# A change to a kernel

A Trainium2 kernel in raw Bass. Each change is traced through the code before it is run; then its result is given, and at the end why.

## The inputs

From the reference program:

~~~python
D_MODEL = 1024
BATCH = 1
SEQ = 128
DEPTH = 2
DEC_BATCH = 1
DEC_SEQ = 512
PAST_LEN = 128
GRID_W = 64
CHUNK = 128
N_MIXERS = 2
N_A = (DEPTH + 1) // 2
N_B = DEPTH // 2
A_HEADS = 4
A_DV = D_MODEL // A_HEADS
A_DK = A_DV // 2
A_IN = 2 * A_HEADS * A_DK + 2 * A_HEADS * A_DV + 4 * A_HEADS
A_FBIAS_LO = 3.0
A_FBIAS_HI = 6.0
B_HEADS = 8
B_DK = D_MODEL // B_HEADS
B_DV = 2 * D_MODEL // B_HEADS
B_IN = 2 * B_HEADS * B_DK + 2 * B_HEADS * B_DV
B_DECAY_BASE = 5.0
ROPE_BASE = 10000.0
D_FF = ((8 * D_MODEL // 3 + 127) // 128) * 128
CONV_W = 3
EPS = 1e-6
kernel_name = 'hybrid_mlstm_retention_diffusion_step'
F32 = jnp.float32
_drawn_inputs = setup_inputs
def setup_inputs(seed: int = 0) -> dict:
    key = jax.random.key(seed)
    ks = jax.random.split(key, 32)
    nrm = lambda k, shape, s: jax.random.normal(k, shape, F32) * s
    f_bias = jnp.linspace(A_FBIAS_LO, A_FBIAS_HI, A_HEADS, dtype=F32)
    b_gate = nrm(ks[10], (N_A, 4, A_HEADS), 0.1)
    b_gate = b_gate.at[:, 1].add(f_bias).at[:, 3].add(f_bias)
    decay = B_DECAY_BASE + jnp.arange(B_HEADS, dtype=F32) + nrm(ks[14], (N_B, 2, B_HEADS), 0.1)
    return {
        'x_prompt': nrm(ks[0], (BATCH, SEQ, D_MODEL), 1.0),
        'x_sample': nrm(ks[1], (DEC_BATCH, DEC_SEQ, D_MODEL), 1.0),
        'state_mlstm_C': nrm(ks[2], (DEC_BATCH, N_A, 2, A_HEADS, A_DK, A_DV), 0.5),
        'state_mlstm_n': nrm(ks[3], (DEC_BATCH, N_A, 2, A_HEADS, A_DK), 0.5),
        'state_mlstm_m': nrm(ks[4], (DEC_BATCH, N_A, 2, A_HEADS), 1.0),
        'state_ret_S': nrm(ks[5], (DEC_BATCH, N_B, 2, B_HEADS, B_DK, B_DV), 1.0),
        'c': nrm(ks[6], (DEC_BATCH, D_MODEL), 1.0),
        'c_ctx': nrm(ks[7], (D_MODEL,), 1.0),
        'norm_gain': 1.0 + nrm(ks[8], (DEPTH, 4, D_MODEL), 0.02),
        'ada_w': nrm(ks[9], (DEPTH, D_MODEL, 6 * D_MODEL), 0.5 * D_MODEL ** -0.5),
        'ada_b': nrm(ks[11], (DEPTH, 6 * D_MODEL), 0.1),
        'ml_w_in': nrm(ks[12], (N_A, D_MODEL, A_IN), D_MODEL ** -0.5),
        'ml_b_gate': b_gate,
        'ml_norm': 1.0 + nrm(ks[13], (N_A, A_HEADS, A_DV), 0.02),
        'ml_w_out': nrm(ks[15], (N_A, A_HEADS * A_DV, D_MODEL), (A_HEADS * A_DV) ** -0.5),
        'ret_w_in': nrm(ks[16], (N_B, D_MODEL, B_IN), D_MODEL ** -0.5),
        'ret_decay': decay,
        'ret_norm': 1.0 + nrm(ks[17], (N_B, B_HEADS, B_DV), 0.02),
        'ret_w_out': nrm(ks[18], (N_B, B_HEADS * B_DV, D_MODEL), (B_HEADS * B_DV) ** -0.5),
        'ffn_w_up': nrm(ks[19], (DEPTH, D_MODEL, 2 * D_FF), D_MODEL ** -0.5),
        'ffn_conv': nrm(ks[20], (DEPTH, CONV_W, 2 * D_FF), 0.5),
        'ffn_conv_b': nrm(ks[21], (DEPTH, 2 * D_FF), 0.02),
        'ffn_w_down': nrm(ks[22], (DEPTH, D_FF, D_MODEL), D_FF ** -0.5),
    }
def setup_inputs(seed=0):
    import zlib
    import numpy as np
    out = dict(_drawn_inputs(seed))
    spreads = {}
    factors = {'ml_norm': 7.803, 'ret_norm': 8.0, 'ffn_conv_b': 4.188}
    for name, (base, spread) in spreads.items():
        noise = np.random.default_rng([zlib.crc32(name.encode()), seed]).standard_normal(out[name].shape)
        drawn = base * np.exp(spread * noise) if base else spread * noise
        out[name] = __import__('jax').numpy.asarray(drawn.astype(out[name].dtype))
    for name, factor in factors.items():
        out[name] = (out[name] * factor).astype(out[name].dtype)
    return out
~~~

## The kernel

This version passes the check below. Parts that the changes do not touch are left out, as marked.

~~~python
from contextlib import ExitStack, contextmanager
import math
import numpy as np
import concourse.bass as bass
from concourse import mybir
F32 = mybir.dt.float32
F32R = mybir.dt.float32r
ACT = mybir.ActivationFunctionType
ALU = mybir.AluOpType
ds = bass.ds
P = 128
D_MODEL = 1024
KT = D_MODEL // P
PROMPT = 128
SAMPLE = 512
TOK = PROMPT + SAMPLE
HALF = TOK // 2
CH = TOK // P
GRID_W = 64
DEPTH = 2
D_FF = 2816
FT = D_FF // P
HALVES = (FT // 2 + 1, FT // 2 - 1)
A_HEADS, B_HEADS = 4, 8
DK, DV = 128, 256
EPS = 1e-6
SLOTS = 4
UNIT = 2048
MASKED = -1e30
COL_GAIN = 0
# ... lines 31 to 34 left out
COL_ADAB = 128
COL_CONV = 256
COL_CONVB = 256 + DEPTH * 3 * 2 * FT
COLS = 5 * P
class Tally:
    def __init__(self):
        self.n, self.turn, self.per = 0, None, 0
    def now(self, back=0):
        n = self.n - back
        return n if self.turn is None else self.turn * self.per + n
    def add(self, k=1):
        self.n += k
        return self.now()
@contextmanager
def loop(eng, turns, **per_turn):
    starts = {}
    with eng.Fori(0, turns) as i:
        for name, (tally, per) in per_turn.items():
            starts[name] = tally.n
            tally.turn, tally.per = i, per
        yield i
    for name, (tally, per) in per_turn.items():
        assert tally.n - starts[name] == per, (name, tally.n - starts[name], per)
        tally.n = starts[name] + per * turns
        tally.turn = None
def hybrid_step(nc, x_prompt, x_sample, st_C, st_n, st_m, st_S, c_lat, c_ctx, norm_gain, ada_w, ada_b,
# ... lines 61 to 63 left out
    with ExitStack() as ctx:
        def sb(name, shape, stack=ctx, dt=F32):
            return stack.enter_context(nc.sbuf_tensor(name, shape, dt))
        def sem(name):
# ... lines 68 to 85 stand in the diff
        def mb(name, shape):
            return sb(name, shape, mixer)
# ... lines 88 to 100 left out
        ml_mem = ExitStack()
# ... lines 102 to 108 stand in the diff
        rf = sb("rf", [64, TOK], ml_mem)
        rA = sb("rA", [64, TOK], ml_mem)
        rM = sb("rM", [64, TOK + 1], ml_mem)
        bcol = sb("bcol", [P, CH, 64], ml_mem)
        eqcol = sb("eqcol", [P, CH, 64], ml_mem)
# ... lines 114 to 118 left out
        Cout = sb("Cout", [P, 2, DV + 1], ml_mem)
        dn = sb("dn", [P, 2], ml_mem)
# ... lines 121 to 127 stand in the diff
        Dm = sb("Dm", [P, B_HEADS, P], ret_mem)
# ... lines 129 to 143 stand in the diff
        io_mem = ExitStack()
        for s in range(2, SLOTS):
# ... lines 146 to 150 left out
        PJ = ctx.enter_context(nc.psum_tensor("PJ", [P, 2, 2, 512], F32))
        AT = ctx.enter_context(nc.psum_tensor("AT", [P, 4, 512], F32))
# ... lines 153 to 159 stand in the diff
        pj_free = [sem("pj_free0"), sem("pj_free1")]
# ... lines 161 to 167 stand in the diff
        scaled_ready, u_ready, y_scaled, x_added = sem("scaled_ready"), sem("u_ready"), sem("y_scaled"), sem("x_added")
        conv_begun, gelu_ready, act_ready = sem("conv_begun"), sem("gelu_ready"), sem("act_ready")
        rope_ready, swap_in = sem("rope_ready"), sem("swap_in")
        score_full, p_ready, kz_ready, qz_ready = sem("score_full"), sem("p_ready"), sem("kz_ready"), sem("qz_ready")
        state_in, ds_full, st_ready, state_out = sem("state_in"), sem("ds_full"), sem("st_ready"), sem("state_out")
        ret_state_in = sem("ret_state_in")
# ... lines 174 to 177 left out
        rowT_full, bc_full, arg_ready, exp_ready, bcol_ready = (sem("rowT_full"), sem("bc_full"), sem("arg_ready"),
                                                                sem("exp_ready"), sem("bcol_ready"))
# ... lines 180 to 184 left out
        HV = [A_HEADS * DV, B_HEADS * DV]
        w_in = [ml_w_in, ret_w_in]
        w_out = [ml_w_out, ret_w_out]
        OUT_TILES = [2, 1]
# ... lines 189 to 194 stand in the diff
        @block.sync
        def _(sp):
            uses = [Tally() for _ in range(SLOTS)]
            def load(slot, src, k, width, outputs):
                if uses[slot].turn is not None or uses[slot].n > 0:
                    sp.wait_ge(made[slot], uses[slot].now())
                dst = ring[slot][:, 0:k * width].rearrange("p (k m) -> p k m", k=k)
                sp.dma_start(dst, src.rearrange("(k p) m -> p k m", p=P)).then_inc(ring_full[slot], 16)
                uses[slot].add(outputs)
            def per(*outputs):
                return {f"s{s}": (uses[s], n) for s, n in enumerate(outputs)}
            splits = [Tally(), Tally()]
            def load_ffn(kind, layer, slot, n, first, up, down):
                if kind == "up":
                    dst = ring[slot][:, :].rearrange("p (b k m) -> p b k m", k=KT, b=2)
                    for b in range(2):
                        sp.dma_start(dst[:, b, :, :], up[:, ds(n * P + (first * P + b * D_FF), P)].rearrange(
                            "(k p) m -> p k m", p=P)).then_inc(ring_full[slot], 16)
                else:
                    half = HALVES[int(first > 0)] // 2
                    dst = ring[slot][:, 0:2 * half * P].rearrange("p (b k m) -> p b k m", k=half, b=2)
                    for b in range(2):
# ... lines 217 to 228 stand in the diff
                    load(1, w[0, :, ds(g * 256 + hk, 256)], KT, 256, 2)
                    load(2, w[0, :, ds(g * 512 + 2 * hk, 256)], KT, 256, CH)
# ... lines 231 to 233 left out
                n, tiles = OUT_UNITS[layer], OUT_TILES[layer]
# ... lines 235 to 238 left out
                for kind, turns, first in FFN:
                    start = kind == "up" and first == 0
                    if start:
# ... lines 242 to 247 stand in the diff
                            load_ffn(kind, layer, s, i * 2 + (s + 2 * start), first, up, down)
                for s in range(2):
# ... lines 250 to 255 stand in the diff
                             ).then_inc(out_done, 16)
            sp.wait_ge(out_done, 16 * CH)
            sp.wait_ge(state_out, 16 * (4 * A_HEADS + 2 * B_HEADS))
# ... lines 259 to 265 stand in the diff
                stn.add()
                pool.wait_ge(sum_zero, stn.now())
# ... lines 268 to 274 left out
            def step_sum(k):
# ... lines 276 to 285 stand in the diff
            pool.dma_start(rows[0:64, 0, :], norm_gain.rearrange("l w (t m) -> (l w t) m", m=P)).then_inc(rows_in, 16)
# ... lines 287 to 298 left out
            for layer in range(DEPTH):
# ... lines 300 to 342 left out
                else:
# ... lines 344 to 350 left out
                    with loop(pool, GROUPS[1], ropn=(ropn, 1), hd=(hd, 2)) as g:
                        pool.wait_ge(rope_ready, ropn.add())
                        for hh in range(2):
                            pool.wait_ge(hn_ready, hd.add() - 1)
                            for d in range(2):
                                pool.tensor_tensor(
                                    qz[d][:, :, :], qk[:, hh, PROMPT:TOK].rearrange("p (c l) -> p c l", l=P),
# ... lines 358 to 367 stand in the diff
            free, actn, own = [Tally(), Tally()], Tally(), Tally()
# ... lines 369 to 381 stand in the diff
                sqn.add()
                a.activation(sq[:, k % 2, :], src, ACT.Square).then_inc(sq_ready, 1)
            def high_weights(s):
# ... lines 385 to 407 stand in the diff
                free[(pjn.n - 1) % 2].add()
# ... lines 409 to 414 left out
            def per(*outputs):
                return {f"o{s}": (outs[s], n) for s, n in enumerate(outputs)}
# ... lines 417 to 427 left out
            for grp, col in ((0, COL_CCTX), (1, COL_C)):
                a.activation(silu_c[:, :, grp:grp + 1], cols[:, col:col + KT].unsqueeze(2), ACT.Silu).then_inc(silu_ready, 1)
            a.wait_ge(pj_free[0], 3)
# ... lines 431 to 444 stand in the diff
                    a.activation(ri[:, :].rearrange("p (b t) -> p b t", b=2), PJ[0:64, s, :, 0:HALF], ACT.Identity,
                                 bias=gbias[:, 0:1]).then_inc(pj_free[s], 1)
                    s = pj_turned()
                    a.activation(rf[:, :].rearrange("p (b t) -> p b t", b=2), PJ[0:64, s, :, 0:HALF], ACT.Identity,
                                 bias=gbias[:, 1:2]).then_inc(pj_free[s], 1)
# ... lines 450 to 458 stand in the diff
                    a.activation(dcy[:, 1, :], dcy[:, 0, :], ACT.Exp, scale=-ln2).then_inc(ret_exp, 1)
# ... lines 460 to 490 left out
                def head_std():
                    hd.add()
                    a.wait_ge(var_ready, hd.now())
                    a.activation(hstd[:, :], mv[:, :, 1], ACT.Sqrt, bias=eps[:, 0:1]).then_inc(hstd_ready, 1)
# ... lines 495 to 500 stand in the diff
                            a.activation(W[:, :, :, :].rearrange("p d c l -> p (d c l)"),
                                         W[:, :, :, :].rearrange("p d c l -> p (d c l)"), ACT.Exp)
                            for d in range(2):
                                bc = chunks(2 * d)
                                for c in range(1, CH):
                                    a.activation(winter[:, d, c - 1, :], bc[:, c, :], ACT.Exp,
                                                 bias=bound[:, d, 1, c:c + 1])
# ... lines 508 to 528 left out
                else:
                    scn_h, stg, onn = Tally(), Tally(), Tally()
                    scn_h.n, stg.n = A_HEADS, A_HEADS
                    with loop(a, GROUPS[1], pjn=(pjn, 18), f0=(free[0], 9), f1=(free[1], 9), **per(4, 4, CH, CH),
                              gate=(gaten, 2), hd=(hd, 2), sc=(scn_h, 2), stg=(stg, 2)) as g:
                        evac_qkv()
                        for hh in range(2):
# ... lines 536 to 549 left out
                            for d in range(2):
                                a.dma_start(new_S[0, 0, d, ds(g * 2 + hh, 1)].rearrange("a k v -> (a k) v"),
                                            Sout[:, d, :]).then_inc(state_out, 16)
# ... lines 553 to 556 left out
                for s in range(OUT_UNITS[layer]):
# ... lines 558 to 564 stand in the diff
                        a.activation(conv[:, b, :].rearrange("p (b t) -> p b t", b=2), PJ[:, s, :, 0:HALF],
                                     ACT.Identity, scale=cols[:, ds(t + (COL_CONV + (layer * 3 + 1) * 2 * FT + b * FT), 1)],
                                     bias=cols[:, ds(t + (COL_CONVB + layer * 2 * FT + b * FT), 1)]).then_inc(conv_begun, 1)
# ... lines 568 to 573 stand in the diff
                    a.wait_ge(act_ready, actn.add())
# ... lines 575 to 582 left out
                for kind, turns, first in FFN:
                    out_per = 2 if kind == "up" else 1
                    tallies = dict(pjn=(pjn, 2 * out_per), f0=(free[0], out_per), f1=(free[1], out_per),
                                   o0=(outs[0], out_per), o1=(outs[1], out_per), l0=(landed[0], 2), l1=(landed[1], 2))
# ... lines 587 to 593 stand in the diff
                            for j in range(2):
# ... lines 595 to 606 left out
        def _(v):
# ... lines 608 to 611 left out
            def link(ins):
                ins.then_inc(dve_own, 1)
                v.wait_ge(dve_own, own.add())
# ... lines 615 to 622 left out
            def per(*outputs):
# ... lines 624 to 630 stand in the diff
                v.tensor_tensor(w_low[s][:, :], ring[s][:, :], w_high[s][:, :].bitcast(F32), ALU.subtract
                                ).then_inc(l_split[s], 1)
            def scale_tiles(src, factor, signal):
                for k in range(KT):
                    for grp, (lo, hi) in enumerate(((0, PROMPT), (PROMPT, TOK))):
# ... lines 636 to 641 stand in the diff
                        s = pj(slot)
                        v.tensor_copy(uT[:, ds(i * len(slots) + k, 1), :].rearrange("p a (b t) -> p (a b) t", b=2),
                                      PJ[:, s, :, 0:HALF]).then_inc(pj_free[s], 1)
            v.memset(eps[:, :], EPS)
            s = pj_turned()
            v.tensor_copy(cols[:, :], PJ[:, s, :, :].rearrange("p b n -> p (b n)")[:, 0:COLS]).then_inc(pj_free[s], 1)
            for c in range(CH):
                s = pj_turned()
# ... lines 650 to 670 stand in the diff
                    pjn.add(2)
# ... lines 672 to 674 left out
                    v.scalar_tensor_tensor(rt[:, :], rf[:, :], -1.0, rf[:, :], ALU.mult, ALU.max).then_inc(rowf_ready, 1)
# ... lines 676 to 694 left out
                    for r in (0, 32):
# ... lines 696 to 701 stand in the diff
                else:
                    B = B_HEADS
                    v.wait_ge(ret_exp, 1)
                    v.tensor_scalar(dcy[:, 2, :], dcy[:, 1, :], -1.0, 1.0, ALU.mult, ALU.add).then_inc(ret_arg, 1)
# ... lines 706 to 882 left out
                def taps(t, b):
# ... lines 884 to 888 left out
                    for tap in (0, 2):
# ... lines 890 to 895 left out
                        if tap == 0:
                            link(ins)
# ... lines 898 to 905 stand in the diff
                    v.tensor_tensor(conv[:, 1, :], conv[:, 0, :], conv[:, 1, :], ALU.mult).then_inc(prod_ready, 1)
                    v.wait_ge(acth_ready, gen.now())
                    at = ds(tile, 1)
                    v.tensor_tensor(act_low[:, at, :], conv[:, 1:2, :], act_high[:, at, :].bitcast(F32), ALU.subtract
                                    ).then_inc(act_ready, 1)
                def down_tile(m, slot, half):
                    s = pj(slot)
                    y = uT[:, ds(m, 1), :].rearrange("p a (b t) -> p (a b) t", b=2)
                    if half == 0:
                        v.tensor_copy(y, PJ[:, s, :, 0:HALF]).then_inc(pj_free[s], 1)
                    else:
# ... lines 917 to 922 stand in the diff
                            outs[s].add(2 * turns)
# ... lines 924 to 931 stand in the diff
                                  h1=(highs[1], 1)) as i:
# ... lines 933 to 935 left out
                        if last:
                            low_weights(1)
                            for j in range(2):
# ... lines 939 to 946 stand in the diff
        @block.tensor
        def _(pe):
            full = [Tally() for _ in range(SLOTS)]
            pjn, free = Tally(), [Tally(), Tally()]
            stn, un, hrn, rown, splits = Tally(), Tally(), Tally(), Tally(), [Tally(), Tally()]
            scn, stc, qzn, hnn, ron = (Tally() for _ in range(5))
            def per(*uses):
                return {f"s{s}": (full[s], n) for s, n in enumerate(uses)}
            def unit(slot, dmas=1):
                full[slot].add(dmas)
                pe.wait_ge(ring_full[slot], full[slot].now() * 16)
            def emptied():
                for s in range(2):
                    pe.wait_ge(pj_free[s], free[s].now())
# ... lines 961 to 971 left out
                return ins
# ... lines 973 to 981 stand in the diff
            for n in range(5):
# ... lines 983 to 985 left out
            for c in range(CH):
                s = pj_slot()
# ... lines 988 to 1010 stand in the diff
                    pe.wait_ge(ml_in, 16 * 11)
                    for kind in range(2):
                        s = pj_slot()
                        for k in range(KT):
                            for b in range(2):
# ... lines 1016 to 1022 stand in the diff
                    ins.then_inc(rowT_full, 1)
                    pe.wait_ge(bcol_ready, 2)
# ... lines 1025 to 1060 left out
                            ins = pe.transpose(chunks(2 * vh)[:, c, :], hn[:, c, vh * P:(vh + 1) * P], ident)
                    ins.then_inc(ht_full, 1)
# ... lines 1063 to 1068 stand in the diff
                            for d in range(2):
                                sel = mlc[0:64, (2 + 4 * d + h) * P:(3 + 4 * d + h) * P]
# ... lines 1071 to 1145 left out
                with loop(pe, 2, pjn=(pjn, 4), f0=(free[0], 2), f1=(free[1], 2), **per(*[int(s < n) for s in range(4)])):
                    for j in range(n):
                        unit(j)
                        w = ring[j][:, 0:kts * tiles * P].rearrange("p (k m) -> p k m", k=kts)
                        for m in range(tiles):
                            s = pj_slot()
# ... lines 1152 to 1158 stand in the diff
                    def w(part, k):
# ... lines 1160 to 1166 left out
                for kind, turns, first in FFN:
# ... lines 1168 to 1170 left out
                    with loop(pe, turns, pjn=(pjn, 2 * out_per), f0=(free[0], out_per), f1=(free[1], out_per),
                              sp0=(splits[0], 1), sp1=(splits[1], 1)):
                        for j in range(2):
                            pe.wait_ge(l_split[j], splits[j].add())
                            for b in range(out_per):
# ... lines 1176 to 1180 left out
                                ins.then_inc(made[j], 1)
# ... lines 1182 to 1187 stand in the diff
                s = c % 2
# ... lines 1189 to 1196 left out
_OUTS = [(1, PROMPT, D_MODEL), (1, SAMPLE, D_MODEL), (1, 1, 2, A_HEADS, DK, DV), (1, 1, 2, A_HEADS, DK),
# ... lines 1198 to 1204 stand in the diff
    ml[:, P:2 * P] = np.where(s >= l, 0.0, MASKED)
    for d in range(2):
        for h in range(A_HEADS):
            at = (2 + 4 * d + h) * P
# ... lines 1209 to 1221 left out
        for part, sign in enumerate((-1.0, 1.0)):
# ... lines 1223 to 1240 left out
~~~

## The check

Each version is built for the chip and then run in the instruction-level simulator with its race detector on. The run must end, and the outputs must be finite and agree with the reference within bounds. A version can fail by a data race, a semaphore race, a deadlock, NaN or inf, wrong values, a read of memory that it has not written, or a refusal by the build. The simulator fills memory that was never written with NaN and refuses most reads of bytes that still belong to an earlier tile.

## Change 1, to the kernel above

~~~diff
--- before.py
+++ after.py
@@ -68,18 +68,20 @@
             return ctx.enter_context(nc.semaphore(name))
         xT = sb("xT", [P, KT, TOK])
         uT = sb("uT", [P, KT, TOK])
-        common = sb("common", [P, 2 * P])
+        common = sb("common", [P, 3 * P])
         cols = sb("cols", [P, COLS])
         silu_c = sb("silu_c", [P, KT, 2])
-        mod = sb("mod", [P, 48, 2])
+        mod = sb("mod", [P, DEPTH, 48, 2])
         pre_a = sb("pre_a", [P, 2, KT, 2])
         post_a = sb("post_a", [P, 2, KT, 2])
         sq = sb("sq", [P, 2, TOK])
         sqsum = sb("sqsum", [P, TOK])
-        rstd = sb("rstd", [P, TOK])
+        tok_rstd = sb("tok_rstd", [P, CH])
+        diag = sb("diag", [P, CH, P])
+        ada_rows = sb("ada_rows", [2, SLOTS, 256])
         eps = sb("eps", [P, 1])
         wait_here = sb("wait_here", [P, 1])
-        ident, mean_w = common[:, 0:P], common[:, P:2 * P]
+        ident, mean_w, ones = common[:, 0:P], common[:, P:P + 1], common[:, 2 * P:3 * P]
         ring = [sb(f"ring{s}", [P, UNIT]) for s in range(2)]
         mixer = ExitStack()
         ring += [sb(f"ring{s}", [P, UNIT], mixer) for s in range(2, SLOTS)]
@@ -102,7 +104,6 @@
         mlc = hT[:, 8:10, :].rearrange("p a t -> p (a t)")
         wg = hT[:, 10:12, :].rearrange("p a t -> p (a t)")[:, 0:KT * 128].rearrange("p (k b r) -> p k b r", k=KT, b=2)
         rone, rt = hT[0:64, 12, :], hT[0:64, 13, :]
-        ada_rows = sb("ada_rows", [2, SLOTS, 256], ml_mem)
         gbias = sb("gbias", [64, 2], ml_mem)
         m0col = sb("m0col", [64, 1], ml_mem)
         ri = sb("ri", [64, TOK], ml_mem)
@@ -121,7 +122,6 @@
         ml_mem.close()
         ret_mem = ExitStack()
         rope = sb("rope", [P, 2 * SAMPLE], ret_mem)
-        swapped = sb("swapped", [P, 4, SAMPLE], ret_mem)
         dcy = sb("dcy", [P, 6, 16], ret_mem)
         zcol = sb("zcol", [P, 2, B_HEADS], ret_mem)
         cdcol = sb("cdcol", [P, 2, B_HEADS], ret_mem)
@@ -129,15 +129,16 @@
         XI = sb("XI", [P, 2, B_HEADS, P], ret_mem)
         Pm = sb("Pm", [P, CH, P], ret_mem)
         Sst = sb("Sst", [P, 2, 4, DV], ret_mem)
+        swapped = Sst[:, :, :, :].rearrange("p d s v -> p (d s v)").rearrange("p (q t) -> p q t", t=SAMPLE)
         Sout = sb("Sout", [P, 2, DV], ret_mem)
         ret_mem.close()
         mixer.close()
         ffn_mem = ExitStack()
+        act_high = sb("act_high", [P, HALVES[0], TOK], ffn_mem, F32R)
         w_high = [sb(f"w_high{s}", [P, UNIT], ffn_mem, F32R) for s in range(2)]
         w_low = [sb(f"w_low{s}", [P, UNIT], ffn_mem, F32R) for s in range(2)]
         u_high = sb("u_high", [P, KT, TOK], ffn_mem, F32R)
         u_low = sb("u_low", [P, KT, TOK], ffn_mem, F32R)
-        act_high = sb("act_high", [P, HALVES[0], TOK], ffn_mem, F32R)
         act_low = sb("act_low", [P, HALVES[0], TOK], ffn_mem, F32R)
         conv = sq
         ffn_mem.close()
@@ -153,7 +154,8 @@
         ATf = AT[:, :, :].rearrange("p b n -> p (b n)")
         def chunks(bank):
             return ATf[:, bank * 512:bank * 512 + TOK].rearrange("p (c l) -> p c l", l=P)
-        stat = AT[:, 2:4, 0:HALF]
+        mean_sq = ATf[:, 1536 + 256:1536 + 256 + CH]
+        rstd = ATf[:, 1024:1024 + TOK]
         ring_full = [sem(f"ring_full{s}") for s in range(SLOTS)]
         made = [sem(f"made{s}") for s in range(SLOTS)]
         turned = sem("turned")
@@ -161,7 +163,8 @@
         const_in, rows_in, x_in, rows_zero = sem("const_in"), sem("rows_in"), sem("x_in"), sem("rows_zero")
         h_split, l_split = [sem("h_split0"), sem("h_split1")], [sem("l_split0"), sem("l_split1")]
         uh_ready, ul_ready, acth_ready, ada_row = sem("uh_ready"), sem("ul_ready"), sem("acth_ready"), sem("ada_row")
-        prod_ready, ada_done = sem("prod_ready"), sem("ada_done")
+        prod_ready, ada_done, mod_ready = sem("prod_ready"), sem("ada_done"), sem("mod_ready")
+        diag_ready, rstd_full = sem("diag_ready"), sem("rstd_full")
         silu_ready, out_ready = sem("silu_ready"), sem("out_ready")
         sq_ready, sq_added, stat_full = sem("sq_ready"), sem("sq_added"), sem("stat_full")
         std_ready, rstd_ready, sum_zero = sem("std_ready"), sem("rstd_ready"), sem("sum_zero")
@@ -189,6 +192,8 @@
         OUT_UNITS = [2, 4]
         EVACS_BEFORE_ML = 4
         EVACS_BEFORE_RET = EVACS_BEFORE_ML + 9 * GROUPS[0] + KT // 2 + FT + KT
+        ADA_START, ADA_NORM, ADA_ROWS = (0, 0, (0, 1, 2, 3), 2), (0, 8, (0, 1, 2, 3), 2), (0, 16, (0, 1, 2, 3), 2)
+        ADA_POST, ADA_PRE, ADA_NEXT = (1, 0, (2, 3), 4), (1, 8, (2, 3), 4), (1, 16, (2, 3), 4)
         FFN = (("up", HALVES[0] // 2, 0), ("down", KT // 2, 0), ("up", HALVES[1] // 2, HALVES[0]),
                ("down", KT // 2, HALVES[0]))
         block = ctx.enter_context(nc.Block())
@@ -217,12 +222,18 @@
                         lo = (first + b * half) * P
                         sp.dma_start(dst[:, b, :, :], down[lo:lo + half * P, ds(n * P, P)].rearrange(
                             "(k p) m -> p k m", p=P)).then_inc(ring_full[slot], 16)
+            def load_ada(part):
+                layer, first, slots, turns = part
+                n = len(slots)
+                with loop(sp, turns, **per(*[int(s in slots) for s in range(SLOTS)])) as i:
+                    for j, s in enumerate(slots):
+                        load(s, ada_w[layer, :, ds((i * n + (first + j)) * 256, 256)], KT, 256, 1)
+            for j in range(SLOTS):
+                load(j, ada_w[0, :, j * 256:(j + 1) * 256], KT, 256, 1)
+            load_ada((0, 4, (0, 1, 2, 3), 1))
+            load_ada(ADA_NORM)
+            load_ada(ADA_ROWS)
             for layer in range(DEPTH):
-                for j in range(4):
-                    load(j, ada_w[layer, :, j * 256:(j + 1) * 256], KT, 256, 1)
-                with loop(sp, 5, **per(1, 1, 1, 1)) as i:
-                    for j in range(4):
-                        load(j, ada_w[layer, :, ds((i * 4 + (4 + j)) * 256, 256)], KT, 256, 1)
                 hk, hv, w = HK[layer], HV[layer], w_in[layer]
                 with loop(sp, GROUPS[layer], **per(4, 4, CH, CH)) as g:
                     load(0, w[0, :, ds(g * 256, 256)], KT, 256, 2)
@@ -242,6 +253,9 @@
                         for s in range(2):
                             sp.wait_ge(made[s], uses[s].now())
                             load_ffn(kind, layer, s, s, first, up, down)
+                        if layer == 0:
+                            load_ada(ADA_POST)
+                            load_ada(ADA_PRE)
                     with loop(sp, turns - start, sp0=(splits[0], 1), sp1=(splits[1], 1)) as i:
                         for s in range(2):
                             sp.wait_ge(l_split[s], splits[s].add())
@@ -250,6 +264,8 @@
                     splits[s].add()
                     uses[s].add(HALVES[0] + HALVES[1] + KT)
                     sp.wait_ge(made[s], uses[s].now())
+                if layer == 0:
+                    load_ada(ADA_NEXT)
             for c in range(CH):
                 sp.wait_ge(out_ready, c + 1)
                 sp.dma_start(y_prompt[0] if c == 0 else y_sample[0, (c - 1) * P:c * P, :], xin[:, c, :]
@@ -259,7 +275,7 @@
             sp.wait_ge(m_out, 32)
         @block.gpsimd
         def _(pool):
-            sqn, yn, stn, hd = Tally(), Tally(), Tally(), Tally()
+            sqn, stn, hd = Tally(), Tally(), Tally()
             def norm_sums(turns, per):
                 pool.wait_ge(stat_full, stn.now())
                 pool.memset(sqsum[:, :], 0.0).then_inc(sum_zero, 1)
@@ -276,10 +292,6 @@
                 pool.wait_ge(sq_ready, sqn.add())
                 pool.wait_ge(sq_added, sqn.now(1))
                 pool.tensor_tensor(sqsum[:, :], sqsum[:, :], sq[:, k % 2, :], ALU.add).then_inc(sq_added, 1)
-            def residual():
-                for k in range(KT):
-                    pool.wait_ge(y_scaled, yn.add())
-                    pool.tensor_tensor(xT[:, k, :], xT[:, k, :], uT[:, k, :], ALU.add).then_inc(x_added, 1)
             pool.memset(rows[:, :, :], 0.0).then_inc(rows_zero, 1)
             pool.wait_ge(rows_zero, 1)
             pool.dma_start(common[:, :], k_common).then_inc(const_in, 16)
@@ -358,10 +370,8 @@
                                     XI[:, d, ds(g * 2 + hh, 1), :].to_broadcast([P, CH - 1, P]),
                                     ALU.mult).then_inc(qz_ready, 1)
                 norm_sums(2, 4)
-                residual()
                 norm_sums(KT, None)
                 norm_sums(KT // 2, 2)
-                residual()
         @block.scalar
         def _(a):
             pjn, sqn, stn, addn, scn, xan = Tally(), Tally(), Tally(), Tally(), Tally(), Tally()
@@ -369,13 +379,13 @@
             gaten, hd, turnn, prodn = Tally(), Tally(), Tally(), Tally()
             outs = [Tally() for _ in range(SLOTS)]
             landed = [Tally(), Tally()]
+            adan = Tally()
             def link(ins):
                 ins.then_inc(act_own, 1)
                 a.wait_ge(act_own, own.add())
             def norm_std():
                 a.wait_ge(stat_full, stn.add())
-                a.activation(rstd[:, :].rearrange("p (b t) -> p b t", b=2), stat, ACT.Sqrt,
-                             bias=eps[:, 0:1]).then_inc(std_ready, 1)
+                a.activation(tok_rstd[:, :], mean_sq, ACT.Sqrt, bias=eps[:, 0:1]).then_inc(std_ready, 1)
             def square(src, k):
                 if sqn.turn is not None or sqn.n >= 2:
                     a.wait_ge(sq_added, sqn.now(1))
@@ -385,23 +395,37 @@
                 a.wait_ge(ring_full[s], landed[s].add(2) * 16)
                 a.wait_ge(made[s], outs[s].now())
                 a.activation(w_high[s][:, :], ring[s][:, :], ACT.Copy).then_inc(h_split[s], 1)
-            def prenorm(which, sub):
+            def ada_row_out(part, n):
+                j = n % len(part[2])
+                a.wait_ge(made[part[2][j]], outs[part[2][j]].add())
+                if n >= len(part[2]):
+                    a.wait_ge(ada_done, adan.n + n // len(part[2]))
+                a.activation(ada_rows[:, j, :], PJ[0:2, j // 2, j % 2, 0:256], ACT.Copy).then_inc(ada_row, 1)
+                if n == len(part[2]) * part[3] - 1:
+                    adan.add(part[3])
+            def prenorm(which, sub, during_squares=None, during_scaling=None):
                 for k in range(KT):
                     if which > 0:
                         a.wait_ge(x_added, xan.add())
                     square(xT[:, k, :], k)
+                    if during_squares:
+                        ada_row_out(during_squares, k)
                 norm_std()
                 for k in range(KT):
+                    if during_scaling and k:
+                        ada_row_out(during_scaling, k - 1)
                     a.wait_ge(scaled_ready, scn.add())
                     for grp, (lo, hi) in enumerate(((0, PROMPT), (PROMPT, TOK))):
                         ins = a.activation(uT[:, k, lo:hi], uT[:, k, lo:hi], ACT.Identity,
-                                           bias=mod[:, sub * 24 + k, grp:grp + 1])
+                                           bias=mod[:, which // 2, sub * 24 + k, grp:grp + 1])
                     ins.then_inc(u_ready, 1)
                     if sub == 1:
                         a.wait_ge(u_ready, (which // 2 * 2 + 1) * KT + k + 1)
                         a.activation(u_high[:, k, :], uT[:, k, :], ACT.Copy).then_inc(uh_ready, 1)
                         if k == 0:
                             high_weights(0)
+                if during_scaling:
+                    ada_row_out(during_scaling, KT - 1)
             def pj(slot):
                 a.wait_ge(made[slot], outs[slot].add())
                 pjn.add()
@@ -431,14 +455,12 @@
             a.wait_ge(pj_free[1], 3)
             free[0].n = free[1].n = 3
             for layer in range(DEPTH):
-                with loop(a, 6, **per(1, 1, 1, 1)) as i:
-                    for j in range(SLOTS):
-                        a.wait_ge(made[j], outs[j].add())
-                        a.activation(ada_rows[:, j, :], PJ[0:2, j // 2, j % 2, 0:256], ACT.Copy).then_inc(ada_row, 1)
-                    a.wait_ge(ada_done, i + (layer * 6 + 1))
-                for s in range(2):
-                    landed[s].add(6)
-                prenorm(layer * 2, 0)
+                if layer == 0:
+                    for n in range(8):
+                        ada_row_out(ADA_START, n)
+                    prenorm(0, 0, during_scaling=ADA_NORM)
+                else:
+                    prenorm(2, 0, during_squares=ADA_NEXT)
                 if layer == 0:
                     a.wait_ge(ml_in, 16 * 11)
                     s = pj_turned()
@@ -450,9 +472,10 @@
                     a.wait_ge(rowf_ready, 1)
                     link(a.activation(rt[:, :], rt[:, :], ACT.Exp, scale=-1.0))
                     a.activation(rt[:, :], rt[:, :], ACT.Ln, bias=1.0).then_inc(rowe_ready, 1)
-                    a.wait_ge(rowT_full, 1)
-                    a.activation(eqcol[:, :, :].rearrange("p c r -> p (c r)"), AT[:, 1, 0:CH * 64], ACT.Exp
-                                 ).then_inc(bcol_ready, 1)
+                    for n in range(8):
+                        ada_row_out(ADA_ROWS, n)
+                    for s in range(2):
+                        landed[s].add(6)
                 else:
                     ln2 = math.log(2.0)
                     a.wait_ge(ret_in, 48)
@@ -495,6 +518,10 @@
                 if layer == 0:
                     for g in range(GROUPS[0]):
                         evac_qkv()
+                        if g == 0:
+                            a.wait_ge(rowT_full, 1)
+                            a.activation(eqcol[:, :, :].rearrange("p c r -> p (c r)"), AT[:, 1, 0:CH * 64], ACT.Exp
+                                         ).then_inc(bcol_ready, 1)
                         for hh in range(2):
                             h = 2 * g + hh
                             a.wait_ge(arg_ready, h + 1)
@@ -558,7 +585,10 @@
                     outs[s].add(2 * OUT_TILES[layer])
                 for s in range(2):
                     landed[s].add(2 * GROUPS[layer] + 2)
-                prenorm(layer * 2 + 1, 1)
+                if layer == 0:
+                    prenorm(1, 1, during_squares=ADA_POST, during_scaling=ADA_PRE)
+                else:
+                    prenorm(3, 1)
                 def up_pair(t, tile, s_in):
                     for b in range(2):
                         s = pj(s_in)
@@ -568,6 +598,7 @@
                         if b == 0:
                             a.wait_ge(pj_free[s], free[s].now())
                             a.activation(conv[:, 0, :], conv[:, 0, :], ACT.Gelu_apprx_tanh).then_inc(gelu_ready, 1)
+                            high_weights(1 - s_in)
                     a.wait_ge(prod_ready, prodn.add())
                     a.activation(act_high[:, ds(tile, 1), :].rearrange("p a t -> p (a t)"), conv[:, 1, :], ACT.Copy
                                  ).then_inc(acth_ready, 1)
@@ -587,7 +618,6 @@
                     if kind == "up":
                         with loop(a, turns, **tallies, act=(actn, 2), prod=(prodn, 2)) as i:
                             for j in range(2):
-                                high_weights(1 - j)
                                 up_pair(i * 2 + (first + j), i * 2 + j, j)
                     elif first == 0:
                         with loop(a, turns, **tallies) as i:
@@ -624,7 +654,10 @@
                 return {f"o{s}": (outs[s], n) for s, n in enumerate(outputs)}
             def norm_rstd():
                 v.wait_ge(std_ready, stn.add())
-                link(v.reciprocal(rstd[:, :], rstd[:, :]))
+                link(v.reciprocal(tok_rstd[:, :], tok_rstd[:, :]))
+                v.tensor_tensor(diag[:, :, :], ident.unsqueeze(1).to_broadcast([P, CH, P]),
+                                tok_rstd[:, :].unsqueeze(2).to_broadcast([P, CH, P]), ALU.mult).then_inc(diag_ready, 1)
+                v.wait_ge(rstd_full, stn.now())
             highs = [Tally(), Tally()]
             def low_weights(s):
                 v.wait_ge(h_split[s], highs[s].add())
@@ -636,6 +669,36 @@
                         ins = v.scalar_tensor_tensor(uT[:, k, lo:hi], src[:, k, lo:hi], factor[:, k, grp:grp + 1],
                                                      rstd[:, lo:hi], ALU.mult, ALU.mult)
                     ins.then_inc(signal, 1)
+                    if signal is y_scaled and k:
+                        add_residual(k - 1)
+                if signal is y_scaled:
+                    add_residual(KT - 1)
+            def add_residual(k):
+                v.wait_ge(y_scaled, yn.add())
+                v.tensor_tensor(xT[:, k, :], xT[:, k, :], uT[:, k, :], ALU.add).then_inc(x_added, 1)
+            def modulate(part, tiles):
+                layer = part[0]
+                v.wait_ge(ada_done, done_after[part])
+                ab = COL_ADAB + layer * 48
+                lo, hi = tiles
+                ins = v.tensor_tensor(mod[:, layer, lo:hi, :], AT[:, 0, 2 * lo:2 * hi].rearrange("p (t g) -> p t g", g=2),
+                                      cols[:, ab + lo:ab + hi].unsqueeze(2).to_broadcast([P, hi - lo, 2]), ALU.add)
+                ins.then_inc(mod_ready, 1)
+                v.wait_ge(mod_ready, modn.add())
+            def gain(layer, w):
+                at = COL_GAIN + (layer * 4 + w) * KT
+                return cols[:, at:at + KT].unsqueeze(2).to_broadcast([P, KT, 2])
+            def pre_factor(layer, sub):
+                link(v.scalar_tensor_tensor(pre_a[:, sub, :, :], mod[:, layer, sub * 24 + 8:sub * 24 + 16, :], 1.0,
+                                            gain(layer, 2 * sub), ALU.add, ALU.mult))
+            def post_factor(layer, sub):
+                link(v.tensor_tensor(post_a[:, sub, :, :], mod[:, layer, sub * 24 + 16:sub * 24 + 24, :],
+                                     gain(layer, 2 * sub + 1), ALU.mult))
+            modn = Tally()
+            done_after, total = {}, 0
+            for part in (ADA_START, ADA_NORM, ADA_ROWS, ADA_POST, ADA_PRE, ADA_NEXT):
+                total += part[3]
+                done_after[part] = total
             def y_copies(turns, slots, outputs):
                 with loop(v, turns, pjn=(pjn, len(slots)), **per(*outputs)) as i:
                     for k, slot in enumerate(slots):
@@ -650,21 +713,11 @@
                 v.tensor_copy(xT[:, :, c * P:(c + 1) * P], PJ[:, s, :, :].rearrange("p b (k t) -> p (b k) t", t=P)
                               ).then_inc(pj_free[s], 1)
             for layer in range(DEPTH):
-                for s in range(SLOTS):
-                    outs[s].add(6)
-                v.wait_ge(ada_done, 6 * (layer + 1))
-                ab = COL_ADAB + layer * 48
-                link(v.tensor_tensor(mod[:, :, :], AT[:, 0, 0:96].rearrange("p (t g) -> p t g", g=2),
-                                     cols[:, ab:ab + 48].unsqueeze(2).to_broadcast([P, 48, 2]), ALU.add))
-                for sub in range(2):
-                    def gain(w):
-                        at = COL_GAIN + (layer * 4 + w) * KT
-                        return cols[:, at:at + KT].unsqueeze(2).to_broadcast([P, KT, 2])
-                    v.scalar_tensor_tensor(pre_a[:, sub, :, :], mod[:, sub * 24 + 8:sub * 24 + 16, :], 1.0,
-                                           gain(2 * sub), ALU.add, ALU.mult)
-                    ins = v.tensor_tensor(post_a[:, sub, :, :], mod[:, sub * 24 + 16:sub * 24 + 24, :],
-                                          gain(2 * sub + 1), ALU.mult)
-                link(ins)
+                if layer == 0:
+                    for s in range(SLOTS):
+                        outs[s].add(6)
+                    modulate(ADA_START, (0, 16))
+                pre_factor(layer, 0)
                 norm_rstd()
                 scale_tiles(xT, pre_a[:, 0], scaled_ready)
                 if layer == 0:
@@ -696,6 +749,10 @@
                         ins = v.tensor_scalar(m0col[r:r + 4, :], rf[r:r + 4, PROMPT - 1:PROMPT] if r == 0 else rf[r:r + 4, 0:1],
                                               -1.0, None, ALU.mult)
                     ins.then_inc(rowb_ready, 1)
+                    modulate(ADA_ROWS, (16, 48))
+                    pre_factor(0, 1)
+                    post_factor(0, 0)
+                    post_factor(0, 1)
                     v.wait_ge(rowT_full, 1)
                     v.tensor_copy(bcol[:, :, :].rearrange("p c r -> p (c r)"), AT[:, 0, 0:CH * 64]).then_inc(bcol_ready, 1)
                     v.wait_ge(bcol_ready, 2)
@@ -898,8 +955,9 @@
                     ins.then_inc(pj_free[s], 1)
                     free[s].add()
                     return s
-                def up_pair(t, tile):
+                def up_pair(t, tile, slot):
                     taps(t, 0)
+                    low_weights(1 - slot)
                     s = taps(t, 1)
                     v.wait_ge(pj_free[s], free[s].now())
                     v.wait_ge(gelu_ready, gen.add())
@@ -917,6 +975,7 @@
                         v.tensor_tensor(y, PJ[:, s, :, 0:HALF], y, ALU.add).then_inc(pj_free[s], 1)
                 free[0].n = free[1].n = pjn.n // 2
                 assert pjn.n % 2 == 0
+                v.wait_ge(state_out, 64 * A_HEADS + layer * 32 * B_HEADS)
                 for kind, turns, first in FFN:
                     if kind == "up":
                         for s in range(2):
@@ -924,8 +983,7 @@
                         with loop(v, turns, own=(own, 4), pjn=(pjn, 4), cv=(cvn, 4), ge=(gen, 2), f0=(free[0], 2),
                                   f1=(free[1], 2), h0=(highs[0], 1), h1=(highs[1], 1)) as i:
                             for j in range(2):
-                                low_weights(1 - j)
-                                up_pair(i * 2 + (first + j), i * 2 + j)
+                                up_pair(i * 2 + (first + j), i * 2 + j, j)
                     else:
                         last = first > 0
                         with loop(v, turns - last, pjn=(pjn, 2), o0=(outs[0], 1), o1=(outs[1], 1), h0=(highs[0], 1),
@@ -939,8 +997,15 @@
                                 down_tile(KT - 2 + j, j, last)
                         for s in range(2):
                             free[s].n = pjn.n // 2
+                if layer == 0:
+                    modulate(ADA_PRE, (0, 32))
                 norm_rstd()
                 scale_tiles(uT, post_a[:, 1], y_scaled)
+                if layer == 0:
+                    modulate(ADA_NEXT, (32, 48))
+                    pre_factor(1, 1)
+                    post_factor(1, 0)
+                    post_factor(1, 1)
             for c in range(CH):
                 s = pj_turned()
                 v.tensor_copy(xin[:, c, :], PJ[:, s, :, :].rearrange("p b n -> p (b n)")).then_inc(out_ready, 1)
@@ -973,9 +1038,14 @@
             def norm_stat():
                 pe.wait_ge(sq_added, 8 * stn.now() + 8)
                 stn.add()
-                for b in range(2):
-                    ins = pe.matmul(AT[:, 2 + b, 0:HALF], mean_w, sqsum[:, b * HALF:(b + 1) * HALF], start=True, stop=True)
+                for c in range(CH):
+                    ins = pe.matmul(mean_sq[:, c:c + 1], sqsum[:, c * P:(c + 1) * P], mean_w, start=True, stop=True)
                 ins.then_inc(stat_full, 1)
+            def norm_rstd():
+                pe.wait_ge(diag_ready, stn.now())
+                d = diag[:, :, :].rearrange("p c t -> p (c t)")
+                pe.matmul(rstd[:, 0:512], ones, d[:, 0:512], start=True, stop=True)
+                pe.matmul(rstd[:, 512:TOK], ones, d[:, 512:TOK], start=True, stop=True).then_inc(rstd_full, 1)
             pe.wait_ge(const_in, 16)
             pe.wait_ge(rows_in, 160)
             s = pj_slot()
@@ -988,23 +1058,33 @@
                 for k in range(KT):
                     ins = pe.transpose(PJ[:, s, k // 4, (k % 4) * P:(k % 4 + 1) * P], xin[:, c, k * P:(k + 1) * P], ident)
                 ins.then_inc(turned, 1)
-            for layer in range(DEPTH):
-                pe.wait_ge(silu_ready, 2)
-                emptied()
-                with loop(pe, 6, **per(1, 1, 1, 1), row=(rown, 4)) as i:
-                    for j in range(SLOTS):
-                        unit(j)
-                        w = ring[j][:, :].rearrange("p (k m) -> p k m", k=KT)
+            def ada(part):
+                layer, first, slots, turns = part
+                n = len(slots)
+                with loop(pe, turns, **per(*[int(s in slots) for s in range(SLOTS)]), row=(rown, n)) as i:
+                    for j, slot in enumerate(slots):
+                        unit(slot)
+                        w = ring[slot][:, :].rearrange("p (k m) -> p k m", k=KT)
                         for k in range(KT):
                             ins = pe.matmul(PJ[0:2, j // 2, j % 2, 0:256], silu_c[:, k, :], w[:, k, :],
                                             start=(k == 0), stop=(k == KT - 1))
-                        ins.then_inc(made[j], 1)
-                    pe.wait_ge(ada_row, rown.add(4))
-                    for n in range(8):
-                        ins = pe.matmul(AT[:, 0, ds(i * 16 + n * 2, 2)], ada_rows[:, n // 2, (n % 2) * P:(n % 2 + 1) * P],
+                        ins.then_inc(made[slot], 1)
+                    pe.wait_ge(ada_row, rown.add(n))
+                    for m in range(2 * n):
+                        ins = pe.matmul(AT[:, 0, ds(i * (4 * n) + (4 * first + 2 * m), 2)],
+                                        ada_rows[:, m // 2, (m % 2) * P:(m % 2 + 1) * P],
                                         ident[0:2, 0:2], start=True, stop=True)
                     ins.then_inc(ada_done, 1)
+            for layer in range(DEPTH):
+                if layer == 0:
+                    pe.wait_ge(silu_ready, 2)
+                    emptied()
+                    ada(ADA_START)
                 norm_stat()
+                norm_rstd()
+                if layer == 0:
+                    pe.wait_ge(mod_ready, 1)
+                    ada(ADA_NORM)
                 un.add(KT)
                 pe.wait_ge(u_ready, un.now())
                 if layer == 0:
@@ -1016,7 +1096,11 @@
                                 ins = pe.matmul(PJ[0:64, s, b, 0:HALF], wg[:, k, kind, :],
                                                 uT[:, k, b * HALF:(b + 1) * HALF], start=(k == 0), stop=(k == KT - 1))
                         ins.then_inc(turned, 1)
+                    emptied()
+                    ada(ADA_ROWS)
+                def turn_gate_rows():
                     pe.wait_ge(rowb_ready, 1)
+                    pe.wait_ge(mod_ready, 2)
                     for n, row in enumerate((ri, rf)):
                         for c in range(CH):
                             ins = pe.transpose(AT[:, n, c * 64:(c + 1) * 64], row[:, c * P:(c + 1) * P], ident[0:64, 0:64])
@@ -1063,6 +1147,8 @@
                 if layer == 0:
                     for g in range(GROUPS[0]):
                         qkv()
+                        if g == 0:
+                            turn_gate_rows()
                         for hh in range(2):
                             h = 2 * g + hh
                             pe.wait_ge(h_ready, h)
@@ -1152,7 +1238,13 @@
                             project(lambda k: w[:, k, m * P:(m + 1) * P], lambda k: hT[:, k, :], kts, s=s
                                     ).then_inc(made[j], 1)
                 norm_stat()
+                norm_rstd()
+                if layer == 0:
+                    ada(ADA_POST)
                 norm_stat()
+                norm_rstd()
+                if layer == 0:
+                    ada(ADA_PRE)
                 un.add(KT)
                 pe.wait_ge(ul_ready, KT * (layer + 1))
                 def project_split(slot, kts, at, high, low, s):
@@ -1182,6 +1274,10 @@
                 for s in range(2):
                     full[s].add(2 * (FT + KT * 2) // 2)
                 norm_stat()
+                norm_rstd()
+                if layer == 0:
+                    pe.wait_ge(mod_ready, 3)
+                    ada(ADA_NEXT)
             pe.wait_ge(x_added, 4 * KT)
             emptied()
             for c in range(CH):
@@ -1198,7 +1294,7 @@
          (1, 1, 2, A_HEADS), (1, 1, 2, B_HEADS, DK, DV)]
 def shape_constants():
     one = np.arange(P)
-    common = np.concatenate([np.eye(P), np.full((P, P), 1.0 / D_MODEL)], axis=1)
+    common = np.concatenate([np.eye(P), np.full((P, P), 1.0 / D_MODEL), np.ones((P, P))], axis=1)
     s, l = one[:, None], one[None, :]
     ml = np.zeros((P, 10 * P))
     ml[:, 0:P] = np.where(s <= l, 0.0, MASKED)
~~~

### Trace

1. The diff, hunk by hunk.
- Buffers: `common` gains `ones`. `mod` becomes per layer. The SBUF `rstd` becomes `tok_rstd` plus `diag`. `ada_rows` moves out of the mixer memory.
- Retention: `swapped` becomes a view of `Sst`.
- FFN memory: `act_high` comes first.
- PSUM: `mean_sq` is in AT bank 3 (columns 256..260 of it). `rstd` covers bank 2 and 128 columns of bank 3.
- New semaphores: `mod_ready`, `diag_ready`, `rstd_full`.
- New parts: `ADA_START/NORM/ROWS` on slots 0..3, and `ADA_POST/PRE/NEXT` on slots 2 and 3.
- SP: layer 0 ada loads come at the start, layer 1 loads around the FFN.
- Pool: `residual` is removed.
- ACT: `norm_std` is changed, `ada_row_out` is new, the `eqcol` Exp and `high_weights` move.
- DVE: rstd, residual, `modulate`, the factors and `low_weights` are changed, `outs[s].add(6)` is now under `layer == 0`, and a `state_out` wait is added.
- PE: token-wise statistics, the `ada(part)` calls and `turn_gate_rows`. The constants grow to match `common`.

2. Space. The base is xT and uT 40960, common 1536, cols 2560, silu 64, mod 768, factors 256, sq 5120, sqsum 2560, tok_rstd 20, diag 2560, ada_rows 4096, eps and wait_here 8, ring 16384, in all 76892 bytes. The FFN adds 30720 + 16384 + 16384 + 20480 + 20480 + 30720 = 135168. The sum is 212060, and small-tile padding adds under 100 bytes. The Trainium skill's SBUF page gives about 208 KiB usable, 212992 bytes. It fits by under 1 KiB.

3. New norm arithmetic. `mean_sq[:, c:c+1]` is a sqsum chunk transposed times a column of 1/1024, so each token gets its mean square on its own partition. `diag` multiplies the identity by the reciprocal, and `ones` times `diag` spreads it over partitions. The two matmuls write 512 columns in bank 2 and 128 in bank 3, so neither crosses a bank. Bank 3 is shared with `mean_sq`: ACT reads that before `std_ready`, DVE follows, and PE waits `diag_ready`. DVE takes `rstd` as its only PSUM tensor input, which is legal. Pool no longer adds the residual and touches no PSUM.

4. Does the next statistic overwrite bank 3 while DVE still reads `rstd`? Its PE wait needs eight more `sq_added`. After a y-norm, the squares wait on `x_added`, and the last of these follows the last scaling read. After a prenorm, PE waits on `u_ready` or `ul_ready`, downstream of all eight scalings. Closed.

5. Ada columns in AT bank 0. START: i = 0, 1 gives columns 0..31, tiles 0..15. NORM with first = 8 gives 32..63, ROWS 64..95. For two slots, POST writes i*8 + 2m, columns 0..31. PRE starts at 32 and NEXT at 64. `done_after` is 2, 4, 6, 10, 14, 18. The modulate ranges (0,16), (16,48), (0,32), (32,48) match. Rewrites of the bank wait `mod_ready` 1, 2 and 3.

6. Is `ada_rows` overwritten while PE still reads it? Within a part, n = 4 waits `ada_done` 1 in START, 3 in NORM and 5 in ROWS; n = 2 in POST waits 7. At a part's start, the `made` wait comes from a PE matmul issued after the previous part's transposing matmuls. The skill's TensorE page states that matmuls complete in program order, so the reads are over.

7. Ring slots 2 and 3 during the FFN. They occupy 16384 bytes, and `act_high` now lies over them with 30720. ACT writes `act_high` only after `ada_row_out` has waited for `made` of all PRE units. NEXT loads come after SP waits `made` for the last down units, PE's last reads of `act_high`. Closed.

8. `turn_gate_rows` after the first `qkv()`. ACT's `eqcol` read sits after `evac_qkv()` for g = 0. DVE still waits `rowT_full` first; the printed evacuation is ACT's, with its tallies counting 18 outputs per group. Whether DVE takes part is left out, and nothing printed shows a cycle. The ordering of `Sst` loads against the `swapped` view is also left out.

9. Count of `made` on slots 2 and 3. PE increments `made[slot]` once for each ada unit. Layer 0 parts give 2 + 2 + 2 = 6 per slot on all four slots. POST, PRE and NEXT each have 4 turns and touch slots 2 and 3 once a turn: 12 more on each of those, none on 0 and 1.
- SP: `load` adds to `uses`, so SP follows.
- PE: the `ada` loop adds to `full`.
- ACT: `ada_row_out` executes `outs[part[2][j]].add()`, twelve times on each of 2 and 3.
- ACT `landed`: slots 0 and 1 need only 6, added once in layer 0.

10. Does DVE's own `outs` follow as well? Its ada adjustment was `for s in range(SLOTS): outs[s].add(6)` in each layer. It now runs only under `if layer == 0`. `modulate` touches `modn` and not `outs`. The FFN's tallies concern slots 0 and 1. No added DVE line adds the 12 for slots 2 and 3. Lines left out are unchanged; if they were right beside the old 6 in layer 1, they cannot also supply 12 now.

11. Does DVE wait on slots 2 and 3 in layer 1? `OUT_UNITS[1]` is 4, PE's output loop covers j = 0..3, and ends each tile with `.then_inc(made[j], 1)`. ACT only skips those outputs by `outs[s].add(2 * OUT_TILES[layer])`, so the evacuation is DVE's `y_copies`: `s = pj(slot)`, then a `tensor_copy` out of `PJ[:, s, :, 0:HALF]`.
   Real count of `made[2]` before the output projection: 6 ada + 2*5 mixer groups + 12 ada + 4*5 retention groups = 48; the first tile raises it to 49. DVE's count is 36, so its wait is for 37. That value was reached during the third retention group's projections. The last trip needs 50 and waits for 38. Slot 3 behaves the same. Slots 0 and 1 carry no deficit.

12. Effect. After copying slot 1's tile, DVE passes slot 2's wait at once and reads PJ while PE is still running the 16-step contraction, or before it starts. PE waits only for the buffer to be free and not for this read. The banks are the same, so the PE write and the DVE read have no order and collide. `pj_free` then rises early too, spreading the fault to later trips. NaN or wrong values could follow, but the unordered access comes first.

13. Weighing. Steps 2 to 7 close. Step 8 leaves unseen details that show no fault. Steps 9 to 12 give a fault on every schedule: DVE's `made[2]` and `made[3]` waits in layer 1 are 12 short. The forecast is a data race on PJ between PE's output-projection matmuls and DVE's `y_copies`.

Verdict before the run: it fails with a data race (chance of passing: 5 in 100).

### Result

The version failed with a data race.

~~~text
PsumBankConflict: PSUM bank conflict (core 0): DVE READ(PJ) and the earlier PE WRITE(PJ) both use PSUM bank 0, partitions 0-31, and nothing orders them: the earlier instruction is PE instruction #5741 and engine DVE is only synchronized with PE instructions through #5738.
Prior Instruction I-7286 :  PE Matmult out=[dt.float32@PJ_set:[[2048, 128], [1, 320]]] in=[dt.float32@hT_set+640:[[10240, 128], [1, 320]], dt.float32@ring2_set+128:[[2048, 128], [1, 128]]] start_tensor_calc=False stop_tensor_calc=False tile_size=(128, 128) tile_position=(0, 0) 
Current Instruction I-4071 : DVE TensorCopy out=[dt.float32@uT_set:R[DVE_tmp_4078][[5120, 128], [1, 640]]] in=[dt.float32@PJ_set:[[2048, 128], [512, 2], [1, 320]]]  update:S[pj_free0]++1
~~~

## Trying a fix

Steps 9 to 12 found this fault. PE #5741 reads `ring2` for slot 2's tile; DVE, synchronized only through #5738, already copies PSUM bank 0 towards `pj_free0`. DVE's `outs[2]` and `outs[3]` need 12 more at the start of layer 1.

~~~diff
--- before.py
+++ after.py
@@ -718,4 +718,7 @@
                         outs[s].add(6)
                     modulate(ADA_START, (0, 16))
+                else:
+                    for s in (2, 3):
+                        outs[s].add(12)
                 pre_factor(layer, 0)
                 norm_rstd()
~~~

In layer 1 DVE's waits for slots 2 and 3 become 49 and 50, the values that PE's output tiles give. `ADA_POST`, `ADA_PRE` and `ADA_NEXT` supply exactly 12 per slot before that layer, so the larger waits can be met. SP, ACT and PE already follow, and no space changes. What remains is a second fault in layer 1's feed-forward part or the final output, which the first run may not have reached. The matching code of layer 0 makes that less likely. Chance of passing: 88 in 100.

The patched version passed the check.

The run confirms that twelve more counts on slots 2 and 3 suffice and that no further fault shows in the simulator; a chip did not run the patched version. The patch cures the fault: DVE now waits for the output tile that it copies. It gives up no overlap that was safe and no part of the change. The literal 12 would have to follow any change in the turns of the three parts.

## Why change 1 failed

The deciding rule comes from the code: a wait for at least a count on a cumulative semaphore shows that a given increment has arrived only if the count also includes every increment that comes before it. Before the change each layer raised all four slots by six ada units, and DVE's `outs[s].add(6)` ran once in each layer, so its waits in `y_copies` kept pace. A chip would be harmed too: the Trainium skill's PSUM page says that a TensorE write and a VectorE read of one bank and quadrant at the same time raise an error, and that colliding reads return wrong data.

The trace in hindsight. The forecast was right, by the real cause. Steps 9 to 11 decided it, with 48 against 36 and the early wait in `y_copies`.

One statement in step 11 is false: 37 "was reached during the third retention group's projections". `made[2]` is 28 before retention and gains 5 a group, so 37 and 38 both fall in the second group. The wait is stale either way.

Step 2's padding "under 100 bytes" was a guess; the build's success settles that the space suffices. Step 8 and the identification of the evacuation in step 11 leaned on left-out lines; the message's TensorCopy into `uT` confirms the latter. The pass of the patched version settles step 8's doubts about a cycle and the `Sst` loads for the simulator only.

To carry over. When a change adds increments to a shared cumulative semaphore or moves them between slots and layers, recount the tally of every engine that later waits on it, including engines that take no part in the new work, against the real count per slot.
